# A change to a kernel

A Trainium2 kernel in raw Bass. Each change is traced through the code before it is run; then its result is given, and at the end why.

## The inputs

From the reference program:

~~~python
D_MODEL = 1024
BATCH = 1
SEQ = 1024
DEPTH = 2
DEC_BATCH = 8
DEC_SEQ = 4
PAST_LEN = 256
PAGE_SIZE = 128
N_A_LAYERS = DEPTH // 2
N_B_LAYERS = DEPTH - N_A_LAYERS
D_RNN = D_MODEL
N_RG_BLOCKS = 8
RG_BLOCK = D_RNN // N_RG_BLOCKS
RG_CONV_W = 4
RG_C = 8.0
HEAD_DIM = 64
N_HEADS = D_MODEL // (2 * HEAD_DIM)
D_K = N_HEADS * 2 * HEAD_DIM
D_V = N_HEADS * 2 * HEAD_DIM
ATTN_SCALE = HEAD_DIM ** -0.5
D_FF = 3 * D_MODEL
FFN_CONV_W = 3
N_BUCKETS = 32
MAX_DISTANCE = 128
Q_BLOCK = 128
EPS = 1e-6
NEG_INF = -1e30
kernel_name = 'yoco_rglru_diffattn_step'
~~~

The reference program's inputs, by name, type and shape:

~~~text
x_prompt: float32 [1, 1024, 1024]
x_sample: float32 [8, 4, 1024]
state_rglru_h: float32 [1, 8, 1024]
state_rglru_conv: float32 [1, 8, 3, 1024]
state_ffn_conv: float32 [2, 8, 2, 6144]
cache_k: float32 [20, 128, 8, 2, 64]
cache_v: float32 [20, 128, 8, 128]
page_table: int32 [8, 2]
rel_bias: float32 [32, 8]
norm_mix: float32 [2, 1024]
norm_ffn: float32 [2, 1024]
final_norm: float32 [1024]
rg_w_in: float32 [1, 1024, 2048]
rg_conv_w: float32 [1, 4, 1024]
rg_conv_b: float32 [1, 1024]
rg_w_a: float32 [1, 8, 128, 128]
rg_b_a: float32 [1, 1024]
rg_w_x: float32 [1, 8, 128, 128]
rg_b_x: float32 [1, 1024]
rg_lambda: float32 [1, 1024]
rg_w_out: float32 [1, 1024, 1024]
kv_norm: float32 [1024]
w_kv: float32 [1024, 2048]
attn_w_q: float32 [1, 1024, 1024]
lam_q1: float32 [1, 64]
lam_k1: float32 [1, 64]
lam_q2: float32 [1, 64]
lam_k2: float32 [1, 64]
attn_subln: float32 [1, 128]
attn_w_o: float32 [1, 1024, 1024]
ffn_w_up: float32 [2, 1024, 6144]
ffn_conv_w: float32 [2, 3, 6144]
ffn_conv_b: float32 [2, 6144]
ffn_w_down: float32 [2, 3072, 1024]
~~~

## The kernel

This version passes the check below. Parts that the changes do not touch are left out, as marked.

~~~python
from contextlib import ExitStack
import numpy as np
import concourse.bass as bass
from concourse import mybir
P = 128
D = 1024
KT = D // P
SEQ = 1024
NB, NS = 8, 4
TS = NB * NS
T = SEQ + TS
NCH = 3
# ... lines 13 to 17 left out
NH = 8
# ... lines 19 to 56 left out
    return 2 * n + 3 if n < 6 else n + 8
def accs_after():
    out = [0] * (2 * KT)
    for n in range(KT):
        out[unit_rec(n)] = acc_rec(n) + 1
        out[unit_gate(n)] = acc_gate(n) + 1
    out += [A_OUT + o + 1 for o in range(KT)]
    def ffn(a):
        r = [up_acc(a, 0, j) + 1 for j in range(4)]
        for g in range(GROUPS):
            if g + 1 < GROUPS:
                r += [up_acc(a, g + 1, j) + 1 for j in range(4)]
            r += [down_acc(a, g, 3) + 1, down_acc(a, g, 7) + 1]
        return r
    out += ffn(A_F0)
    out += [A_A + 1, A_A + 2] + [None] * (3 * NH - 2)
    out += [A_O + o + 1 for o in range(KT)]
    return out + ffn(A_F1)
AFTER = accs_after()
assert len(AFTER) == NU
C_GMIX0, C_GFFN0, C_GKV, C_GMIX1, C_GFFN1, C_GOUT = (8 * i for i in range(6))
C_RGW = 48
C_RGB = C_RGW + RW * KT
C_BA = C_RGB + KT
C_BX = C_BA + KT
C_LAM = C_BX + KT
C_SUB = C_LAM + KT
C_FW = C_SUB + 1
NFC = (FW + 1) * 2 * FT
NCOL = C_FW + 2 * NFC
REL0 = SEQ - 1
LINE = SEQ + P
SROWS = 2 * TS
NKEY = PAST + NS
SCOLS = TS + PAST
TILES = (0, 7, 1, 6, 2, 5, 3, 4)
STEPS = NH * 8
LEAD = 16
RATE = 9
PRODUCTS = (3 * NH - 2) * NCH * KT
def tile_of(g):
    return TILES[g % 8]
def halves(g):
    return tile_of(g) // 4 + 1
def filled(g):
    return min(LEAD + RATE * (g + 1), PRODUCTS)
def chunks_by(g, more):
    return min(LEAD + RATE * g + more, PRODUCTS) // KT
def ring_order():
# ... lines 106 to 122 stand in the diff
def program(nc, I, O, S):
    F32, F32R, I32 = mybir.dt.float32, mybir.dt.float32r, mybir.dt.int32
    ALU, ACT = mybir.AluOpType, mybir.ActivationFunctionType
    X_AXIS = mybir.AxisListType.X
    with ExitStack() as ctx:
        top = [(nc.sbuf_base + 63) // 64 * 64]
        def at(name, shape, dt, offset):
            assert offset + 4 * int(np.prod(shape[1:])) <= nc.sbuf_usable_end, name
            return nc.alloc_sbuf_tensor_at(name, shape, dt, offset=offset)
        def sb(name, shape, dt=F32):
            t = at(name, shape, dt, top[0])
            top[0] += (4 * int(np.prod(shape[1:])) + 31) // 32 * 32
            return t
        b0 = top[0]
        X = sb("x", [P, KT, T])
        a0 = top[0]
        Y = sb("y", [P, KT, T])
        n0 = top[0]
        XNH = sb("xn_hi", [P, KT, T], F32R)
        XNL = sb("xn_lo", [P, KT, T], F32R)
        n1 = top[0]
        w0 = top[0]
        WRAW = sb("w_raw", [P, 2, KT, P])
        WHI = sb("w_hi", [P, 2, KT, P], F32R)
        WLO = sb("w_lo", [P, 2, KT, P], F32R)
        w1 = top[0]
        COL = sb("columns", [P, NCOL])
        ONES = sb("ones", [P, P])
        IDENT = sb("ident", [P, P])
        EPSC = sb("eps", [P, 1])
        CARRY = sb("carriers", [P, 11])
        HBA = sb("half_b_a", [P, KT])
        HBX = sb("half_b_x", [P, KT])
        SP2 = sb("softplus_twice", [P, KT])
        SPM = sb("softplus_minus_4", [P, KT])
        SPT = sb("softplus_tmp", [P, 4, KT])
        NLAM = sb("neg_lambda", [P, 4])
        SUBG = sb("subln_scaled", [P, 1])
        CROW = sb("sample_row_factor", [P, 1])
        T8 = sb("tmp8", [P, NB])
        RST = sb("rg_conv_state", [P, KT, NB, RW - 1])
        H0 = sb("rg_h_state", [P, KT, NB])
        RTAIL = sb("rg_conv_tails", [P, KT, NB + 1, RW - 1])
        HTAIL = sb("rg_h_tails", [P, KT, NB + 1])
        r0 = top[0]
        RINV = sb("inverse_rms", [P, T])
        l0 = top[0]
        LINEW = 1088
        Z = [sb(f"line{i}", [P, LINEW]) for i in range(7)]
# ... lines 172 to 199 left out
        for p, place in enumerate((xr, yr)):
            for name, hi, lo in (("q", QHI, QLO), ("k", KHI, KLO)):
                hi.append(place(f"{name}_high{p}", [P, SEQ], F32R))
                lo.append(place(f"{name}_low{p}", [P, SEQ], F32R))
# ... lines 204 to 217 left out
        SMK = cr("sample_mask", [SROWS, TS])
        QP = cr("q_padded", [P, NB * (SROWS + 1)])
        QD = cr("q_dense", [P, SROWS])
        KS = cr("k_sample", [P, TS])
        VS = cr("v_sample", [TS, P])
        OQ = fr("o_q", [P, 2, 8, P])
        OSM = fr("o_sample", [P, NH, TS])
        OSQ = fr("o_sample_sq", [P, NH, TS])
        SW = fr("sample_w_t", [P, NPG, TS])
        SWN = fr("sample_w_new_t", [TS, TS])
        SC1 = fr("sample_c1", [P, NPG, TS])
        SCN = fr("sample_c1_new", [TS, TS])
# ... lines 230 to 234 left out
        PS = ctx.enter_context(nc.psum_tensor("psum", [P, 8, 512], F32))
# ... lines 236 to 266 left out
        ev_done, ev_free = sem("ev_done"), [sem("ev_free0"), sem("ev_free1")]
# ... lines 268 to 276 left out
        osm_done, sosq_done, sostd_done, son_done, osh_done, osl_done = (
            sem(n) for n in ("osm_done", "sosq_done", "sostd_done", "son_done", "osh_done", "osl_done"))
# ... lines 279 to 306 left out
        def bank(e):
            return 6 + EV[e] % 2
        def wait_event(eng, *e):
            eng.wait_ge(ev_done, EV[e] + 1)
        def wait_event_read(eng, *e):
            eng.wait_ge(ev_free[EV[e] % 2], EV[e] // 2 + 1)
# ... lines 313 to 330 left out
        def _(sp):
# ... lines 332 to 357 left out
            def sample_bias(h):
                for r in range(2 * NS):
                    off = REL0 - PAST - r % NS
                    sp.dma_start(SBI[r * NB:(r + 1) * NB, TS:SCOLS + NS],
# ... lines 362 to 385 left out
            for h in range(NH):
# ... lines 387 to 389 left out
                if h + 1 < NH:
                    wait_event(sp, "scores", h)
                    key_pages(h + 1)
                    wait_event_read(sp, "scores", h)
# ... lines 394 to 422 left out
        def _(pool):
            pool.memset(ONES[:, :], 1.0).then_inc(pool_const, 1)
            pool.memset(EPSC[:, :], EPS).then_inc(pool_const, 1)
            pool.memset(IDENT[:, :], 0.0).then_inc(pool_const, 1)
            pool.wait_ge(pool_const, 3)
            pool.affine_select(out=IDENT[:, :], in_=IDENT[:, :], compare_op=ALU.not_equal, fill=1.0,
# ... lines 429 to 476 left out
            for r in range(2 * NS):
                pool.wait_ge(mask_done, r + 1)
                pool.affine_select(out=SMK[:, :].rearrange("p (b s) -> p b s", b=NB),
                                   in_=SMK[:, :].rearrange("p (b s) -> p b s", b=NB),
                                   compare_op=ALU.not_equal, fill=0.0, base=-NB * r,
# ... lines 482 to 525 left out
        def _(pe):
# ... lines 527 to 544 left out
            def norm_sum(r):
                pe.wait_ge(sum_done, KT * (r + 1))
                pe.matmul(PS[:, 6, :], ONES[:, :], Z[2][:, 0:512], start=True, stop=True)
                pe.matmul(PS[:, 7, :], ONES[:, :], Z[2][:, 512:SEQ], start=True, stop=True
                          ).then_inc(sum_mm, 1)
                pe.wait_ge(root_done, 2 * r + 1)
                pe.matmul(PS[:, 6, 0:TS], ONES[:, :], Z[2][:, SEQ:T], start=True, stop=True
# ... lines 552 to 635 left out
            def fill(n):
                for j in range(pos[0], min(pos[0] + n, PRODUCTS)):
                    q, k = divmod(j, KT)
                    m, c = divmod(q, NCH)
                    if j == 0:
                        wait_read(pe, A_A)
                    if q >= 2 and k == 0:
                        pe.wait_ge(raw_done, q - 1)
                    if c == 0 and k == 0:
                        pe.wait_ge(w_lo, U_A + 2 + m + 1)
                    s, cols = (U_A + m) % 2, slice(c * CH, (c + 1) * CH)
                    pe.matmul(PS[:, q % 2, 0:CH], WHI[:, s, k, :], XNH[:, k, cols],
                              start=(k == 0), stop=False)
                    pe.matmul(PS[:, q % 2, 0:CH], WLO[:, s, k, :], XNH[:, k, cols],
                              start=False, stop=False)
                    last = pe.matmul(PS[:, q % 2, 0:CH], WHI[:, s, k, :], XNL[:, k, cols],
                                     start=False, stop=(k == KT - 1))
                    if k == KT - 1:
                        last.then_inc(chunk_done, 1)
                pos[0] = min(pos[0] + n, PRODUCTS)
            def open_event(*e):
                if EV[e] >= 2:
                    pe.wait_ge(ev_free[EV[e] % 2], EV[e] // 2)
                return bank(e)
            def scores(g):
                h, t = divmod(g, 8)
                i, p = tile_of(g), h % 2
                n = (i + 1) * P
                if t == 0:
                    pe.wait_ge(qkl_done, 2 * h + 2)
                if g:
                    pe.wait_ge(ttr_done, 2 * g)
                for b in range(0, n, 512):
                    w = min(512, n - b)
                    for j, (q, k) in enumerate(((QHI, KHI), (QLO, KHI), (QHI, KLO))):
                        for c in range(2):
                            rows = slice(c * HD, (c + 1) * HD)
                            last = pe.matmul(PS[:, 2 + 2 * c + b // 512, 0:w],
                                             q[p][rows, i * P:(i + 1) * P], k[p][rows, b:b + w],
                                             start=(j == 0), stop=(j == 2))
                            if j == 2 and b + w == n:
                                last.then_inc(s_done, 1)
            def turn_weights(g):
                pe.wait_ge(wc_done, g + 1)
                for half in range(halves(g)):
                    z = open_event("w", g, half)
                    for b in range(4 * half, min(4 * half + 4, tile_of(g) + 1)):
                        last = pe.transpose(PS[:, z, (b % 4) * P:(b % 4 + 1) * P],
                                            PR0[g % 4][:, b * P:(b + 1) * P], IDENT[:, :])
                    last.then_inc(ev_done, 1)
            def values(g):
                i, p = tile_of(g), g // 8 % 2
                wait_weights_read(pe, g)
                if g % 8 == 0:
                    wait_event_read(pe, "v", g // 8, 1)
                z = open_event("o", g)
                for b in range(i + 1):
                    last = pe.matmul(PS[:, z, 0:P], WTS[g % 2][:, b * P:(b + 1) * P], V[p][:, b, :],
                                     start=(b == 0), stop=(b == i))
                last.then_inc(ev_done, 1)
            def turn_values(h):
                n = 3 * h + 2
                wait_raw(pe, n)
                for half in range(2):
                    z = open_event("v", h, half)
                    for b in range(4):
                        j = 4 * half + b
                        last = pe.transpose(PS[:, z, b * P:(b + 1) * P],
                                            RAW[n % 2][:, j * P:(j + 1) * P], IDENT[:, :])
                    last.then_inc(ev_done, 1)
                z = open_event("v", h, 2)
                pe.transpose(PS[0:TS, z, 0:P], RAW[n % 2][:, SEQ:T], IDENT[:, :]).then_inc(ev_done, 1)
            def sample_scores(h):
                pe.wait_ge(kc_in, 256 * (h + 1))
                pe.wait_ge(qs_done, h + 1)
                pe.wait_ge(ks_done, h + 1)
                z = open_event("scores", h)
                pe.matmul(PS[0:SROWS, z, 0:TS], QD[:, :], KS[:, :], start=True, stop=True)
                for b in range(NB):
                    last = pe.matmul(PS[0:SROWS, z, TS:SCOLS], QP[:, b * SROWS:(b + 1) * SROWS],
                                     KC[:, NPG * b:NPG * (b + 1), :].rearrange("p g s -> p (g s)"),
                                     start=(b == 0), stop=(b == NB - 1))
                last.then_inc(ev_done, 1)
            def sample_weights(h):
                pe.wait_ge(spn_done, h + 1)
                z = open_event("weights", h)
                pe.transpose(PS[0:TS, z, 0:SROWS], SPR[:, 0:TS], IDENT[0:SROWS, 0:SROWS])
                for g in range(NPG):
                    last = pe.transpose(PS[:, z, (g + 1) * SROWS:(g + 2) * SROWS],
                                        SPR[:, TS + g * P:TS + (g + 1) * P],
                                        IDENT[0:SROWS, 0:SROWS])
                last.then_inc(ev_done, 1)
            def sample_output(h):
                pe.wait_ge(vc_in, 256 * (h + 1))
                pe.wait_ge(sw_done, 2 * h + 2)
                wait_event_read(pe, "v", h, 2)
                z = open_event("output", h)
                pe.matmul(PS[:, z, 0:TS], VS[:, :], SWN[:, :].rearrange("p (s b) -> p b s", s=NS),
                          start=True, stop=False)
                for b in range(NB):
                    for g in range(NPG):
                        last = pe.matmul(PS[:, z, NS * b:NS * (b + 1)], VC[:, NPG * b + g, :],
                                         SW[:, g, b:TS:NB], start=False,
                                         stop=(b == NB - 1 and g == NPG - 1))
                last.then_inc(ev_done, 1)
            def turn_output(h, half):
                pe.wait_ge(on_done, h + 1)
                z = open_event("ot", h, half)
                for b in range(4):
                    last = pe.transpose(PS[:, z, b * P:(b + 1) * P], OQ[:, h % 2, 4 * half + b, :],
                                        IDENT[:, :])
                last.then_inc(ev_done, 1)
            def project(ks):
                for k in ks:
                    pe.wait_ge(nlo_done, 4 * KT + k + 1)
                    for j in range(2):
                        if k == 0:
                            pe.wait_ge(w_lo, U_O + j + 1)
                        last = product(j, k, A_O + j, XNH[:, k, :], XNL[:, k, :], k == 0, k == KT - 1)
                        if k == KT - 1:
                            last.then_inc(acc_done, 1)
# ... lines 757 to 792 stand in the diff
            turn_output(NH - 1, 0)
            turn_output(NH - 1, 1)
            project((NH - 1,))
            for s in range(2, KT):
                unit(U_O + s, A_O + s, release=(s == KT - 1))
            wait_event_read(pe, "ot", NH - 1, 0)
            wait_event_read(pe, "ot", NH - 1, 1)
            ffn(1, U_F1, A_F1, 5 * KT, 3)
            wait_read(pe, A_F1 + F_ACCS - 1)
            norm_sum(4)
        @block.scalar
        def _(act):
            step = Steps(act, act_step)
            def square(r, k):
                if k >= 2:
                    act.wait_ge(sum_done, KT * r + k - 1)
                act.activation(Z[k % 2][:, 0:T], X[:, k, :], ACT.Square).then_inc(sq_done, 1)
            def high(gain, k):
                act.activation(XNH[:, k, :], X[:, k, :], ACT.Copy, scale=col(gain + k)
                               ).then_inc(nhi_done, 1)
            def root(r):
                act.wait_ge(sum_mm, 2 * r + 1)
                act.activation(RINV[:, 0:SEQ].rearrange("p (b t) -> p b t", b=2), PS[:, 6:8, :],
                               ACT.Sqrt, bias=EPSC[:, :], scale=1.0 / D).then_inc(root_done, 1)
                act.wait_ge(sum_mm, 2 * r + 2)
                act.activation(RINV[:, SEQ:T], PS[:, 6, 0:TS], ACT.Sqrt, bias=EPSC[:, :],
                               scale=1.0 / D).then_inc(root_done, 1)
            def norm_after_units(r, a0, gain, released):
                for k in range(KT - 1):
                    wait_read(act, a0 + k)
                    square(r, k)
                for k in range(KT - 1):
                    act.wait_ge(xn_free, KT - 1 + released + k + 1)
                    high(gain, k)
                wait_read(act, a0 + KT - 1)
                high(gain, KT - 1)
                square(r, KT - 1)
                root(r)
            act.dma_start(LAMV[:, :, :], I["lam"]).then_inc(lam_in, 16)
            for k in range(KT):
                act.dma_start(X[:, k, :], I["x"][:, k, :]).then_inc(x_in[k], 16)
            act.dma_start(TAB[0:BUCKETS, :], I["rel_bias"]).then_inc(tab_in, 16)
            act.dma_start(HOT[:, :], I["one_hot"]).then_inc(tab_in, 16)
            act.dma_start(RST[:, :, :, :], I["rg_conv_state"]).then_inc(rst_in, 16)
            act.dma_start(H0[:, :, :], I["rg_h_state"]).then_inc(rst_in, 16)
            act.dma_start(FST[:, :, :, :], I["ffn_state"][0]).then_inc(fst_in, 16)
            act.wait_ge(pool_const, 4)
            def bias_line():
                act.wait_ge(line_mm, 1)
                act.activation(BLN[:, 0:SEQ].rearrange("h (c n) -> h c n", c=2), PS[0:NH, 6:8, :],
                               ACT.Copy, scale=-1.0).then_inc(line_read, 1)
# ... lines 844 to 853 left out
            act.activation(SPT[:, 1], SPT[:, 0], ACT.Exp, scale=-1.0).then_inc(act_const, 1)
# ... lines 855 to 860 left out
            def tap(n):
# ... lines 862 to 867 left out
                act.activation(Z[6][:, 0:m], Z[4][:, 0:m], ACT.Identity, scale=col(C_RGW + n),
                               bias=col(C_RGB + n)).then_inc(rec_tap, 1)
# ... lines 870 to 878 left out
            def recurrence(n):
# ... lines 880 to 882 left out
                act.activation(as_acc(Z[6][:, 0:T]), acc(acc_diag(n)), ACT.Tanh, scale=0.5,
                               bias=HBA[:, n:n + 1]).then_inc(acc_free[acc_diag(n) % 2], 1)
                wait_acc(act, acc_diag(n) + 1)
                act.wait_ge(h_done, n + 1)
                act.activation(as_acc(Z[1][:, 0:T]), acc(acc_diag(n) + 1), ACT.Tanh, scale=0.5,
                               bias=HBX[:, n:n + 1]).then_inc(acc_free[(acc_diag(n) + 1) % 2], 1)
                wait_read(act, acc_diag(n))
                act.activation(Z[2][:, 0:T], Z[6][:, 0:T], ACT.Tanh, scale=SP2[:, n:n + 1],
                               bias=SP2[:, n:n + 1]).then_inc(s_ready, 1)
                act.activation(Z[3][:, 0:T], Z[6][:, 0:T], ACT.Exp, scale=SPM[:, n:n + 1],
                               bias=SPM[:, n:n + 1])
                act.wait_ge(s_ready, n + 1)
                act.activation(Z[2][:, 0:T], Z[2][:, 0:T], ACT.Sqrt).then_inc(sqrt_ready, 1)
# ... lines 896 to 920 left out
            def ffn(l, a0):
                q = FS[l]
                TMP = (Z[6], Z[3])
                def up(g, i=None):
                    for t in range(2):
                        f = 2 * g + t
                        for v in range(2):
# ... lines 928 to 944 left out
                            act.activation(TMP[v][:, 0:m], Z[4 + v][:, 0:m], ACT.Identity,
                                           scale=w0, bias=wb).then_inc(q["tap_done"], 1)
# ... lines 947 to 981 left out
            def sample_queries(h):
                if h == 0:
                    act.wait_ge(q_zero, 2)
                else:
                    wait_event(act, "scores", h - 1)
                for c in range(2):
                    q = slice(c * HD, (c + 1) * HD)
                    new = RAW[3 * h % 2][q, SEQ:T].rearrange("p (b s) -> p b s", b=NB)
                    act.activation(QP[q, :].rearrange("p (b x) -> p b x", x=SROWS + 1)[
                        :, :, c * TS:(c + 1) * TS:NB], new, ACT.Copy)
                    last = act.activation(QD[q, c * TS:(c + 1) * TS].rearrange(
                        "p (s b) -> p b s", s=NS), new, ACT.Copy)
                last.then_inc(qs_done, 1)
            def keys_out(h):
                n = 3 * h + 1
                act.dma_start(O["k"][:, h, :], RAW[n % 2][:, :]).then_inc(kv_out[n % 2], 16)
                if h:
                    wait_event(act, "scores", h - 1)
                act.activation(KS[:, :], RAW[n % 2][:, SEQ:T], ACT.Copy).then_inc(ks_done, 1)
            def values_out(h):
                n = 3 * h + 2
                wait_raw(act, n)
                act.dma_start(O["v"][:, h, :], RAW[n % 2][:, :]).then_inc(kv_out[n % 2], 16)
                for half in range(2):
                    wait_event(act, "v", h, half)
                    act.activation(V[h % 2][:, 4 * half:4 * half + 4, :].rearrange("p t e -> p (t e)"),
                                   PS[:, bank(("v", h, half)), :], ACT.Copy
                                   ).then_inc(ev_free[EV["v", h, half] % 2], 1)
                wait_event(act, "v", h, 2)
                if h:
                    wait_event(act, "output", h - 1)
                act.activation(VS[:, :], PS[0:TS, bank(("v", h, 2)), 0:P], ACT.Copy
                               ).then_inc(ev_free[EV["v", h, 2] % 2], 1)
            def weights_back(g):
                if g >= 2:
                    wait_event(act, "o", g - 2)
                n = (tile_of(g) + 1) * P
                for half in range(halves(g)):
                    e = ("w", g, half)
                    wait_event(act, *e)
                    lo, hi = 512 * half, min(n, 512 * half + 512)
                    act.activation(WTS[g % 2][:, lo:hi], PS[:, bank(e), 0:hi - lo], ACT.Copy
                                   ).then_inc(ev_free[EV[e] % 2], 1)
            def exponentials(g):
                h, i = g // 8, tile_of(g)
                for c in range(2):
                    act.wait_ge(ttr_done, 2 * g + c + 1)
                    pr = PR[c][g % (4 - 2 * c)][:, 0:(i + 1) * P]
                    act.activation(pr, pr, ACT.Exp, scale=-1.0, bias=MX[:, g % 4, c:c + 1],
                                   accum_out=SSUM[:, h % 2, c, i:i + 1]).then_inc(e_done, 1)
            def square_sum(g):
                h, i = g // 8, tile_of(g)
                wait_event_read(act, "o", g)
                if g:
                    act.wait_ge(osq_done, g)
                act.activation(JUNK[:, :], OQ[:, h % 2, i, :], ACT.Square,
                               accum_out=SQS[:, h % 2, i:i + 1]).then_inc(osq_done, 1)
            def deviation(h):
                act.wait_ge(var_done, h + 1)
                act.activation(SM[:, 2], SM[:, 1], ACT.Sqrt, scale=1.0 / P).then_inc(std_done, 1)
            def output_back(h, half):
                e = ("ot", h, half)
                if h and half == 0:
                    act.wait_ge(o_out, 16 * h)
                wait_event(act, *e)
                act.activation(OTB[:, 512 * half:512 * (half + 1)], PS[:, bank(e), :], ACT.Copy,
                               scale=SUBG[:, :]).then_inc(ev_free[EV[e] % 2], 1)
                if half == 1:
                    wait_event_read(act, "ot", h, 0)
                    wait_event_read(act, "ot", h, 1)
                    act.dma_start(S["o"][:, h, :], OTB[:, :]).then_inc(o_out, 16)
            def sample_exponentials(h):
                wait_event_read(act, "scores", h)
                act.activation(SPR[:, :], SPR[:, :], ACT.Exp, scale=-1.0, bias=SST[:, 0:1],
                               accum_out=SST[:, 1:2]).then_inc(sexp_done, 1)
            def sample_second(h):
                e = ("weights", h)
                wait_event(act, *e)
                if h:
                    act.wait_ge(sw_done, 2 * h)
                act.activation(SC1[:, :, :], PS[:, bank(e), SROWS:3 * SROWS].rearrange(
                    "p (g r) -> p g r", g=NPG)[:, :, TS:SROWS], ACT.Copy).then_inc(sc1_done, 1)
                act.activation(SCN[:, :], PS[0:TS, bank(e), TS:SROWS], ACT.Copy).then_inc(sc1_done, 1)
            def high_o(h):
                act.wait_ge(o_back[h], 16)
                act.activation(XNH[:, h, 0:SEQ], XNL[:, h, 0:SEQ].bitcast(F32), ACT.Copy
                               ).then_inc(nhi_done, 1)
            high_qk(0)
            sample_queries(0)
            high_qk(1)
# ... lines 1072 to 1093 stand in the diff
                    sample_queries(h + 1)
                if t == 6 and h + 1 < NH:
                    high_qk(3 * h + 4)
# ... lines 1097 to 1118 stand in the diff
                e = ("ot", NH - 1, half)
                wait_event(act, *e)
                act.activation(XNH[:, NH - 1, 512 * half:512 * (half + 1)], PS[:, bank(e), :], ACT.Copy,
                               scale=SUBG[:, :]).then_inc(nhi_done if half else osh_done, 1)
            act.dma_start(FST[:, :, :, :], I["ffn_state"][1]).then_inc(fst_in, 16)
            norm_after_units(3, A_O, C_GFFN1, KT - 1)
            act.wait_ge(fst_in, 32)
            ffn(1, A_F1)
            for k in range(KT):
                wait_read(act, down_acc(A_F1, GROUPS - 1, k))
                square(4, k)
            root(4)
        @block.vector
        def _(dve):
            step = Steps(dve, dve_step)
            MUL, ADD, SUB = ALU.mult, ALU.add, ALU.subtract
            def conv_first(src, tmp, taps, bias, hist):
                n = SEQ + NB * (hist + NS)
                if bias is not None:
                    step(dve.tensor_scalar(tmp[:, 0:n], src[:, 0:n], taps[0], bias, MUL, ADD))
                for j in range(1, hist):
                    step(dve.scalar_tensor_tensor(tmp[:, 0:n], src[:, j:j + n], taps[j],
                                                  tmp[:, 0:n], MUL, ADD))
            def conv_last(src, tmp, dst, taps, hist, signal):
                dve.scalar_tensor_tensor(dst[:, 0:SEQ], src[:, hist:hist + SEQ], taps[hist],
                                         tmp[:, 0:SEQ], MUL, ADD)
                dve.scalar_tensor_tensor(dst[:, SEQ:T].rearrange("p (b s) -> p b s", b=NB),
                                         samples(src, hist)[:, :, hist:hist + NS], taps[hist],
                                         samples(tmp, hist)[:, :, 0:NS], MUL, ADD
                                         ).then_inc(signal, 1)
            def evac_line(a, line, hist, i=None, m=0):
                wait_acc(dve, a, i, m)
                b = 3 * (a % 2)
                c2, left = 2 * CH, SEQ - 2 * CH
                dve.tensor_tensor(line[:, hist:hist + c2].rearrange("p (c t) -> p c t", c=2),
                                  PS[:, b:b + 2, 0:CH],
                                  RINV[:, 0:c2].rearrange("p (c t) -> p c t", c=2), MUL)
                dve.tensor_tensor(line[:, hist + c2:hist + SEQ], PS[:, b + 2, 0:left],
                                  RINV[:, c2:SEQ], MUL)
                dve.tensor_tensor(samples(line, hist)[:, :, hist:hist + NS],
                                  PS[:, b + 2, left:CH].rearrange("p (b s) -> p b s", b=NB),
                                  RINV[:, SEQ:T].rearrange("p (b s) -> p b s", b=NB), MUL
                                  ).then_inc(acc_free[a % 2], 1)
            def evac(a, line, i=None, m=0):
                wait_acc(dve, a, i, m)
                dve.tensor_tensor(as_acc(line), acc(a), as_acc(RINV[:, :]), MUL
                                  ).then_inc(acc_free[a % 2], 1)
            def add_square(r, k):
                dve.wait_ge(sq_done, KT * r + k + 1)
# ... lines 1168 to 1412 left out
            def evac_chunks(upto):
                for q in range(taken[0], upto):
                    m, c = divmod(q, NCH)
                    n = m + 2
                    cols = slice(c * CH, (c + 1) * CH)
                    if c == 0:
                        line_free(n)
                    dve.wait_ge(chunk_done, q + 1)
                    if n % 3 == 0:
                        dve.scalar_tensor_tensor(RAW[n % 2][:, cols], PS[:, q % 2, 0:CH], -HD ** -0.5,
                                                 RINV[:, cols], MUL, MUL).then_inc(raw_done, 1)
                    else:
                        dve.tensor_tensor(RAW[n % 2][:, cols], PS[:, q % 2, 0:CH], RINV[:, cols], MUL
                                          ).then_inc(raw_done, 1)
                taken[0] = max(taken[0], upto)
            def output_rows(g):
                h, i = g // 8, tile_of(g)
                wait_event(dve, "o", g)
                if g >= 16 and g % 8 == 0:
                    wait_event(dve, "ot", h - 2, 1)
                e = EV["o", g]
                dve.tensor_copy(OQ[:, h % 2, i, :], PS[:, 6 + e % 2, 0:P]).then_inc(ev_free[e % 2], 1)
# ... lines 1435 to 1462 left out
            def variance(h):
                dve.wait_ge(osq_done, 8 * (h + 1))
                s0 = SSUM[:, h % 2, 0, :]
                if h:
                    dve.wait_ge(std_done, h)
                step(dve.tensor_tensor(SM[:, 1], s0, s0, MUL))
                dve.scalar_tensor_tensor(SM[:, 1], SM[:, 1], P * EPS, SQS[:, h % 2, :], MUL, ADD
                                         ).then_inc(var_done, 1)
            def scaled(h):
                dve.wait_ge(std_done, h + 1)
                step(dve.reciprocal(SM[:, 2], SM[:, 2]))
                dve.tensor_tensor(OQ[:, h % 2, :, :], OQ[:, h % 2, :, :],
                                  SM[:, 2].unsqueeze(2).to_broadcast([P, 8, P]), MUL
                                  ).then_inc(on_done, 1)
            def sample_biases(h):
                dve.wait_ge(sb_in, 128 * (h + 1))
                dve.wait_ge(mask_done, 2 * NS + 1)
                dve.tensor_tensor(SBI[:, 0:TS].rearrange("p (b s) -> p b s", b=NB),
                                  SBI[:, SCOLS:SCOLS + NS].unsqueeze(1).to_broadcast([SROWS, NB, NS]),
                                  SMK[:, :].rearrange("p (b s) -> p b s", b=NB), ADD
                                  ).then_inc(sb_ready, 1)
            def sample_biased(h):
                e = EV["scores", h]
                wait_event(dve, "scores", h)
                if h:
                    wait_event(dve, "weights", h - 1)
                dve.wait_ge(sb_ready, h + 1)
                dve.memset(CARRY[:, 3:4], 0.0)
                dve.tensor_tensor_reduce(SPR[:, :], PS[0:SROWS, 6 + e % 2, 0:SCOLS], SBI[:, 0:SCOLS],
                                         1.0, 3e38, ADD, ALU.min, SST[:, 0:1]
                                         ).then_inc(ev_free[e % 2], 1)
            def sample_normalized(h):
                dve.wait_ge(sexp_done, h + 1)
                step(dve.reciprocal(SST[:, 2:3], SST[:, 1:2]))
                dve.tensor_scalar(SPR[:, :], SPR[:, :], SST[:, 2:3], CROW[0:SROWS, :], MUL, MUL
                                  ).then_inc(spn_done, 1)
            def sample_combined(h):
                e = EV["weights", h]
                z = 6 + e % 2
                dve.wait_ge(sc1_done, 2 * h + 2)
                if h:
                    wait_event(dve, "output", h - 1)
                dve.tensor_tensor(SWN[:, :], PS[0:TS, z, 0:TS], SCN[:, :], ADD).then_inc(sw_done, 1)
                dve.tensor_tensor(SW[:, :, :], PS[:, z, SROWS:3 * SROWS].rearrange(
                    "p (g r) -> p g r", g=NPG)[:, :, 0:TS], SC1[:, :, :], ADD).then_inc(sw_done, 1)
                dve.wait_ge(sw_done, 2 * h + 2)
                dve.memset(CARRY[:, 4:5], 0.0).then_inc(ev_free[e % 2], 1)
            def sample_rows(h):
                e = EV["output", h]
                wait_event(dve, "output", h)
                dve.tensor_copy(OSM[:, h, :], PS[:, 6 + e % 2, 0:TS]).then_inc(ev_free[e % 2], 1)
            def low_o(h):
                dve.wait_ge(nhi_done, 4 * KT + h + 1)
                dve.tensor_tensor(XNL[:, h, 0:SEQ], XNL[:, h, 0:SEQ].bitcast(F32),
# ... lines 1517 to 1549 stand in the diff
            step(dve.reciprocal(OSQ[:, :, :], OSQ[:, :, :]))
            dve.tensor_tensor(OSM[:, :, :], OSM[:, :, :], OSQ[:, :, :], MUL).then_inc(son_done, 1)
            dve.wait_ge(osh_done, 1)
            dve.scalar_tensor_tensor(XNL[:, :, SEQ:T], OSM[:, :, :], SUBG[:, :],
                                     XNH[:, :, SEQ:T].bitcast(F32), MUL, SUB).then_inc(osl_done, 1)
            low_o(NH - 2)
            output_rows(STEPS - 2)
            output_rows(STEPS - 1)
            variance(NH - 1)
            scaled(NH - 1)
            for half in range(2):
                e = EV["ot", NH - 1, half]
                cols = slice(512 * half, 512 * (half + 1))
                dve.wait_ge(*((nhi_done, 4 * KT + NH) if half else (osh_done, 2)))
                dve.scalar_tensor_tensor(XNL[:, NH - 1, cols], PS[:, 6 + e % 2, :], SUBG[:, :],
                                         XNH[:, NH - 1, cols].bitcast(F32), MUL, SUB
                                         ).then_inc(ev_free[e % 2], 1)
            dve.wait_ge(ev_free[EV["ot", NH - 1, 0] % 2], EV["ot", NH - 1, 0] // 2 + 1)
            dve.wait_ge(ev_free[EV["ot", NH - 1, 1] % 2], EV["ot", NH - 1, 1] // 2 + 1)
            dve.memset(CARRY[:, 6:7], 0.0).then_inc(nlo_done, 1)
            dve.wait_ge(x_back, 16)
            norm_after_units(3, A_O, 5, C_GFFN1)
            ffn(1, A_F1)
            for k in range(KT):
                add_to_x(down_acc(A_F1, GROUPS - 1, k), k)
                add_square(4, k)
            inverse(4)
            for k in range(KT):
                dve.scalar_tensor_tensor(Y[:, k, :], X[:, k, :], col(C_GOUT + k), RINV[:, :],
                                         MUL, MUL).then_inc(yt_done, 1)
_OUTPUTS = {
    "y": (P, KT, T), "rg_h": (P, KT, NB + 1), "rg_conv": (P, KT, NB + 1, RW - 1),
    "ffn_conv": (2, P, 2 * FT, NB + 1, FW - 1), "k": (P, KT, T), "v": (P, KT, T),
}
def _tiles(a, rest=()):
    a = np.asarray(a)
    return a.reshape(a.shape[0] // P, P, *a.shape[1:]).swapaxes(0, 1)
def _weight_units(w):
    k, n = w.shape
    return w.reshape(k // P, P, n // P, P).transpose(2, 1, 0, 3)
def _ffn_units(up, down):
    u = _weight_units(up)
    d = down.reshape(GROUPS, 2, P, 2, 4, P).transpose(0, 3, 2, 4, 1, 5).reshape(GROUPS, 2, P, KT, P)
    ups = [np.stack([u[f], u[FT + f]]) for f in range(FT)]
    parts = [ups[0], ups[1]]
    for g in range(GROUPS):
        if g + 1 < GROUPS:
            parts += [ups[2 * g + 2], ups[2 * g + 3]]
        parts.append(d[g])
# ... lines 1599 to 1610 left out
def kernel(x_prompt, x_sample, state_rglru_h, state_rglru_conv, state_ffn_conv, cache_k, cache_v,
# ... lines 1612 to 1618 left out
    x = np.concatenate([f["x_prompt"].reshape(SEQ, D), f["x_sample"].reshape(TS, D)])
# ... lines 1620 to 1677 left out
~~~

## The check

Each version is built for the chip and then run in the instruction-level simulator with its race detector on. The run must end, and the outputs must be finite and agree with the reference within bounds. A version can fail by a data race, a semaphore race, a deadlock, NaN or inf, wrong values, a read of memory that it has not written, or a refusal by the build. The simulator fills memory that was never written with NaN and refuses most reads of bytes that still belong to an earlier tile.

## Change 1, to the kernel above

~~~diff
--- before.py
+++ after.py
@@ -106,17 +106,17 @@
     order = []
     for g in range(STEPS + 3):
         h, t = divmod(g, 8)
+        if g >= 3:
+            order.append(("o", g - 3))
         if 2 <= g < STEPS + 2:
             order += [("w", g - 2, b) for b in range(halves(g - 2))]
-        if g < STEPS and t == 2:
+        if g < STEPS and t == 1:
             order += [("v", h, 0), ("v", h, 1), ("v", h, 2)]
-        if g < STEPS and t in (1, 3, 5):
+        if g < STEPS and t in (0, 2, 4):
             order.append((("scores", "weights", "output")[t // 2], h))
-        if g >= 3:
-            order.append(("o", g - 3))
-        if g < STEPS and h and t >= 6:
-            order.append(("ot", h - 1, t - 6))
-        if g == STEPS:
+        if g < STEPS and h and t in (5, 6):
+            order.append(("ot", h - 1, t - 5))
+        if g == STEPS - 2:
             order.append(("squares",))
     return order + [("ot", NH - 1, 0), ("ot", NH - 1, 1)]
 EV = {e: n for n, e in enumerate(ring_order())}
@@ -757,36 +757,36 @@
             fill(LEAD)
             for g in range(STEPS):
                 h, t = divmod(g, 8)
-                scores(g)
-                fill(RATE // 3)
+                if g >= 3:
+                    values(g - 3)
                 if g >= 2:
                     turn_weights(g - 2)
+                scores(g)
+                fill(RATE)
+                if t == 0:
+                    sample_scores(h)
+                if t == 1:
+                    turn_values(h)
                 if t == 2:
-                    turn_values(h)
-                fill(RATE // 3)
-                if t == 1:
-                    sample_scores(h)
-                if t == 3:
                     sample_weights(h)
-                if t == 5:
+                if t == 4:
                     sample_output(h)
-                if g >= 3:
-                    values(g - 3)
-                fill(RATE - 2 * (RATE // 3))
-                if h and t >= 6:
-                    turn_output(h - 1, t - 6)
+                if h and t in (5, 6):
+                    turn_output(h - 1, t - 5)
+                if g == STEPS - 2:
+                    pe.wait_ge(sosq_done, 1)
+                    z = open_event("squares")
+                    pe.matmul(PS[:, z, 0:NH * TS], ONES[:, :],
+                              OSQ[:, :, :].rearrange("p h t -> p (h t)"),
+                              start=True, stop=True).then_inc(ev_done, 1)
+            values(STEPS - 3)
             turn_weights(STEPS - 2)
-            values(STEPS - 3)
-            pe.wait_ge(sosq_done, 1)
-            z = open_event("squares")
-            pe.matmul(PS[:, z, 0:NH * TS], ONES[:, :], OSQ[:, :, :].rearrange("p h t -> p (h t)"),
-                      start=True, stop=True).then_inc(ev_done, 1)
-            turn_weights(STEPS - 1)
             pe.wait_ge(raw_done, PRODUCTS // KT)
             pe.wait_ge(ttr_done, 2 * STEPS)
             pe.wait_ge(osl_done, 1)
             project(range(0, 2))
             values(STEPS - 2)
+            turn_weights(STEPS - 1)
             project(range(2, 4))
             values(STEPS - 1)
             project(range(4, NH - 1))
@@ -1072,22 +1072,20 @@
             keys_out(0)
             for g in range(STEPS):
                 h, t = divmod(g, 8)
-                if h and t == 7:
-                    output_back(h - 1, 0)
-                if h > 1 and t == 0:
-                    output_back(h - 2, 1)
-                if t == 4:
+                if h and t >= 6:
+                    output_back(h - 1, t - 6)
+                if t == 3:
                     sample_second(h)
+                if t == 2:
+                    values_out(h)
                 if g >= 2:
                     weights_back(g - 2)
-                if t == 2:
-                    values_out(h)
                 exponentials(g)
-                if t == 2:
+                if t == 1:
                     sample_exponentials(h)
-                if g >= 4:
-                    square_sum(g - 4)
-                if h and t == 4:
+                if g >= 3:
+                    square_sum(g - 3)
+                if h and t == 3:
                     deviation(h - 1)
                 if t == 4 and h + 1 < NH:
                     high_qk(3 * h + 3)
@@ -1097,22 +1095,22 @@
                     keys_out(h + 1)
                 if g >= STEPS - 6:
                     high_o(g - (STEPS - 6))
-                if g == STEPS - 2:
+                if g == STEPS - 3:
                     act.wait_ge(osm_done, 1)
                     act.activation(OSQ[:, :, :], OSM[:, :, :], ACT.Square).then_inc(sosq_done, 1)
-            output_back(NH - 2, 1)
+                if g == STEPS - 1:
+                    wait_event(act, "squares")
+                    act.activation(OSQ[:, :, :].rearrange("p h t -> p (h t)"),
+                                   PS[:, bank(("squares",)), 0:NH * TS], ACT.Sqrt, scale=1.0 / P,
+                                   bias=EPSC[:, :]).then_inc(ev_free[EV["squares",] % 2], 1)
             weights_back(STEPS - 2)
-            square_sum(STEPS - 4)
-            wait_event(act, "squares")
-            act.activation(OSQ[:, :, :].rearrange("p h t -> p (h t)"),
-                           PS[:, bank(("squares",)), 0:NH * TS], ACT.Sqrt,
-                           scale=1.0 / P, bias=EPSC[:, :]).then_inc(ev_free[EV["squares",] % 2], 1)
-            weights_back(STEPS - 1)
             act.wait_ge(son_done, 1)
             act.activation(XNH[:, :, SEQ:T], OSM[:, :, :], ACT.Copy, scale=SUBG[:, :]
                            ).then_inc(osh_done, 1)
             high_o(NH - 2)
-            for g in range(STEPS - 3, STEPS):
+            square_sum(STEPS - 3)
+            weights_back(STEPS - 1)
+            for g in range(STEPS - 2, STEPS):
                 square_sum(g)
             deviation(NH - 1)
             for half in range(2):
@@ -1517,33 +1515,32 @@
                                   XNH[:, h, 0:SEQ].bitcast(F32), SUB).then_inc(nlo_done, 1)
             for g in range(STEPS):
                 h, t = divmod(g, 8)
-                if g >= 4:
-                    output_rows(g - 4)
-                if t == 2:
+                if t == 1:
                     sample_biased(h)
-                if t == 4:
+                if t == 3:
                     sample_combined(h)
-                if t == 6:
+                if t == 5:
                     sample_rows(h)
+                if g >= 3:
+                    output_rows(g - 3)
                 biased(g)
-                evac_chunks(chunks_by(g, RATE // 3))
+                evac_chunks(chunks_by(g, 0))
                 if g:
                     combine(g - 1)
-                if t == 1:
+                if t == 0:
                     sample_biases(h)
-                if t == 3:
+                if t == 2:
                     sample_normalized(h)
+                if h and t == 3:
+                    variance(h - 1)
                 if h and t == 4:
-                    variance(h - 1)
-                if h and t == 5:
                     scaled(h - 1)
-                if g == STEPS - 2:
+                if g == STEPS - 3:
                     wait_event_read(dve, "output", NH - 1)
                     dve.memset(CARRY[:, 5:6], 0.0).then_inc(osm_done, 1)
-                evac_chunks(chunks_by(g, 2 * (RATE // 3)))
+                evac_chunks(chunks_by(g, RATE // 2 + 1))
                 if g >= STEPS - 6:
                     low_o(g - (STEPS - 6))
-            output_rows(STEPS - 4)
             combine(STEPS - 1)
             output_rows(STEPS - 3)
             wait_event_read(dve, "squares")
~~~

### Trace

1. The diff, in order.
   - `ring_order`: `("o", g - 3)` moves ahead of the w events. The v events go to t 1, the sample events to t 0/2/4, ot to t 5/6, and squares to g = STEPS - 2. This renumbers EV, hence the parity of banks 6/7 and the counts of `ev_free[0/1]`.
   - PE loop: values(g-3), turn_weights(g-2), scores(g), one `fill(RATE)`, then the side events. The squares matmul enters the loop at g = 62. In the tail, turn_weights(63) moves after values(62).
   - ACT loop: output_back at t 6/7, sample_second at t 3, values_out at t 2, sample_exponentials at t 1, square_sum(g-3), and deviation at t 3. The OSQ Square is at g = 61 and the squares Sqrt at the end of step 63. The tail is reordered.
   - DVE loop: the sample steps move one t earlier, output_rows(g-3) comes before biased, the evac_chunks limits become 0 and 5, variance is at t 3 and scaled at t 4, and the osm_done increment is at g = 61.

2. Does the PE issue events in ring order? At each g, PE opens o, then w, then scores (t 0), v (t 1), weights (t 2), output (t 4), ot (t 5, 6), and squares at g = 62. The ring has the same sequence. In the tail, PE does values(61), turn_weights(62), values(62), turn_weights(63), values(63), then the ot pair. The ring gives o61, w62 at g = 64, o62, w63 at g = 65, and o63 at g = 66. The orders agree.

3. Do the filled products keep pace? After `fill(RATE)` of step g there are 25+9g products (capped at 528). The last chunk begun is q = (24+9g)//8, and its wait is `raw_done` ≥ q-1 = (16+9g)//8. DVE's first evac at step g goes up to `chunks_by(g, 0)` = (16+9g)//8, after biased(g), whose scores(g) PE issues before the fill. These chunks were complete by step g-1. For g = 0, q reaches 3 and needs raw_done 2, and the evac gives 2. For g = 1, q reaches 4 and needs 3, and (25)//8 = 3. The second evac, (21+9g)//8, stays below the 25+9g products already filled. No cycle arises here.

4. Is the v line ready for turn_values at t 1? Line 3h+2 needs 9h+3 chunks. The first evac at g = 8h+1 reaches (72h+25)//8 = 9h+3. The q line 3h+3 needs 9h+6, and the second evac at t 3 gives (72h+48)//8 = 9h+6, before high_qk at t 4. The k line needs 9h+9, and the second evac at t 6 gives (72h+75)//8 = 9h+9, which meets the high_qk at t 6. The body of `line_free` is left out. Its v-line reuse falls at t 4, after values_out at t 2.

5. Do the side events free their banks in time during a middle head? scores (t 0) is freed by `sample_biased` at the start of DVE t 1. v0, v1 and v2 (PE t 1) are freed by ACT values_out at t 2, before weights_back, which matches the ring. weights (t 2) needs sc1_done from ACT at the start of t 3 and is freed by DVE at the start of t 3. output (t 4) is freed at the start of DVE t 5. ot0 and ot1 (t 5, 6) are freed by ACT at the start of t 6 and t 7. In each case the reader sits before that engine's wait for a later ring event.

6. Are data reuses ordered? For V[h%2], values waits for the v1 read, and opening v2 had already waited for v0's free. WTS[g%2] is rewritten after `wait_event(act, "o", g - 2)`, issued by PE one step earlier. OQ is overwritten behind `wait_event(dve, "ot", h - 2, 1)`. The statistics chain runs as follows: square_sum(8h-1) is in ACT step 8h+2, variance(h-1) in DVE t 3, deviation in ACT t 3, scaled in DVE t 4, and turn_output at t 5. It closes through osq_done, var_done, std_done and on_done.

7. Does the squares input arrive? sample_rows(7) is at the start of DVE step 61, and osm_done is incremented later in step 61. ACT waits for it at the end of its step 61 and then increments sosq_done. PE waits for `sosq_done` 1 at the end of step 62. This half is met.

8. Which event numbers surround squares? Steps 0 to 7 hold 5 o, 9 w, 3 v and 3 sample events, 20 in all. Each of heads 1 to 6 holds 8 + 12 + 3 + 3 + 2 = 28, which gives 188. Steps 56 to 62 add 3, 6, 3, 3, 3, 4 and 4, which is 26. Squares is the last of these, number 213. Step 63 then opens o60 = 214, w(61,0) = 215 and w(61,1) = 216, since 61 % 8 = 5 gives tile 5 and two halves.

9. Can PE open w(61,0)? `open_event` waits `ev_free[1]` ≥ 215 // 2 = 107. The odd events 1 to 213 number exactly 107, so the free of squares itself is required. Independently of the absolute count, w(61,0) is squares + 2 and shares its bank.

10. Who frees squares, and when? Only ACT, by the Sqrt with `.then_inc(ev_free[EV["squares",] % 2], 1)`, under `if g == STEPS - 1` at the end of step 63. Earlier in that same step ACT runs `if g >= 2: weights_back(g - 2)`, which is weights_back(61). Its first bank wait is `wait_event(act, "w", 61, 0)`, `ev_done` ≥ 216. Only PE's turn_weights(61) can raise it that far, and that sits behind the open of step 9.

11. Can anything else break the circle? `ev_done` is raised by the PE event matmuls and transposes in ring order, so after squares and o60 it stands at 215, one short of 216. No later ring event can be issued, since PE processes its queue in order. Every other odd event has its own single free, all already counted in the 107. The scheduler cannot reorder anything: this is raw code with each engine's stream fixed. ACT never reaches the Sqrt, and PE never reaches the transposes.

12. Could an earlier point in ACT's step 63 stall differently? output_back(6,1) needs ot(6,1) = 212, issued by PE in step 62 before squares. o60 = 214 needs 212 freed, which output_back does. So PE gets through values(60), and both engines arrive at the circle.

13. The remaining tail: son_done, osh_done, osl_done and project(0..1) follow squares in order, and OSQ's reciprocal waits for the squares read. None of it is reached.

14. Weighing: the printed lines show no race earlier, and the ordinary heads close. At g = 63 the wait PE → squares free → ACT after weights_back(61) → w(61,0) → PE is a closed cycle on every schedule. The forecast is a hang near the end of the attention loop.

Verdict before the run: it deadlocks (chance of passing: 2 in 100).

### Result

The version deadlocked.

~~~text
DeadlockException: Deadlock detected!
simulate(): machine quiescent with 52 timeline(s) still parked — deadlock:
  core 0 I-13990: parked on SemWait { wait: SyncWait { sync_type: semaphore, id: 185, ant_name: Some("ev_free1"), wait_mode: sem_ge_imm, wait_value: Some(107), wait_reg: None }, receive_overhead_ns: 29 }
  core 0 I-140
~~~

## Trying a fix

Steps 9 and 10 found it. The cut message shows the wait `ev_free1` ≥ 107, which is 215 // 2 in `open_event("w", 61, 0)`. The missing increment is the squares `Sqrt`, placed after `weights_back(61)` in ACT step 63. The repair must put this `Sqrt` before that call and after `output_back(6, 1)`, following ring order.

~~~diff
--- before.py
+++ after.py
@@ -1079,4 +1079,9 @@
                 if t == 2:
                     values_out(h)
+                if g == STEPS - 1:
+                    wait_event(act, "squares")
+                    act.activation(OSQ[:, :, :].rearrange("p h t -> p (h t)"),
+                                   PS[:, bank(("squares",)), 0:NH * TS], ACT.Sqrt, scale=1.0 / P,
+                                   bias=EPSC[:, :]).then_inc(ev_free[EV["squares",] % 2], 1)
                 if g >= 2:
                     weights_back(g - 2)
@@ -1099,9 +1104,4 @@
                     act.wait_ge(osm_done, 1)
                     act.activation(OSQ[:, :, :], OSM[:, :, :], ACT.Square).then_inc(sosq_done, 1)
-                if g == STEPS - 1:
-                    wait_event(act, "squares")
-                    act.activation(OSQ[:, :, :].rearrange("p h t -> p (h t)"),
-                                   PS[:, bank(("squares",)), 0:NH * TS], ACT.Sqrt, scale=1.0 / P,
-                                   bias=EPSC[:, :]).then_inc(ev_free[EV["squares",] % 2], 1)
             weights_back(STEPS - 2)
             act.wait_ge(son_done, 1)
~~~

Squares is event 213. Its matmul needs only `sosq_done` from ACT step 61 and the free of event 211 from `weights_back(60)`, so ACT can run the `Sqrt` before `weights_back(61)`. That gives the 107th odd free and opens event 215. The event numbers and counts stay as they were. The tail's opens of 217 to 222 also find their frees in order. The risk left is a race or wait in left-out helpers such as `line_free`, reached for the first time. Chance of passing: 84 in 100.

The patched version passed the check.

The run confirms that the circle is gone and that the tail completes in the simulator; the patched version was not run on a chip. The patch cures the fault and gives up no overlap: `("w", 61, 0)` follows squares on PE anyway. The forecast's "`line_free`, reached for the first time" is false: `chunks_by` hits its cap of 66 at step 57, so the failing run had already passed those calls. The plan's "after `output_back(6, 1)`" is no requirement: squares opens on the free of event 211, not of 212, so the `Sqrt` could also stand before that call. Only its place before `weights_back(61)` matters for this circle.

## Why change 1 failed

Each engine takes its own stream in program order, as the code fixes it, so a bank's reader has to stand before its engine's wait for the next event on that bank, or for anything that PE issues after opening it. The original kept this: PE opened squares after `turn_weights(STEPS - 2)`, and ACT ran the Sqrt before `weights_back(STEPS - 1)`. A chip would hang too, since the Trainium skill's page on debugging hangs names unsatisfiable semaphore waits as a cause (not run).

The trace in hindsight. The cause was reached before the run. Steps 9 to 11 decided it and hold, and the recount in step 8 holds. Step 4 leaned on the left-out body of `line_free`. The pass of the patched version shows that the ring order, the evacuation pace and the tail of steps 2 to 7 and 13 hold in the simulator. Why 52 timelines were parked is not explained by the trace.

To carry over. When an event is moved within a ring of two PSUM banks shared by several engines, pair each event with the event two places later. Then check that the reader of the earlier one stands, in its own engine's stream, before any wait that needs the later one or something PE issues after it, whether directly or through another engine.
